# A change to a kernel

A Trainium2 kernel in raw Bass. Each change is traced through the code before it is run; then its result is given, and at the end why.

## The inputs

From the reference program:

~~~python
D_MODEL = 1024
BATCH = 1
SEQ = 256
DEPTH = 2
MLA_HEADS = 4
MLA_NOPE = 128
MLA_ROPE = 64
MLA_V = 128
MLA_Q_RANK = 384
MLA_KV_RANK = 256
ROPE_THETA = 10000.0
DIFF_HEADS = 4
DIFF_QK = 64
DIFF_V = 2 * DIFF_QK
MIX_WIDTH = MLA_HEADS * MLA_V + DIFF_HEADS * DIFF_V
IN_SIZES = (MLA_Q_RANK, MLA_KV_RANK, MLA_ROPE,
            DIFF_HEADS * 2 * DIFF_QK, DIFF_HEADS * 2 * DIFF_QK, DIFF_HEADS * DIFF_V)
IN_COLS = MLA_Q_RANK + MLA_KV_RANK + MLA_ROPE + 3 * DIFF_HEADS * 2 * DIFF_QK
NUM_BUCKETS = 32
MAX_DISTANCE = 128
D_FF_DENSE = 2816
N_EXPERTS = 8
TOP_K = 2
D_FF_EXPERT = 3584
N_DENSE = (DEPTH + 1) // 2
N_MOE = DEPTH // 2
DN_ALPHA = (2 * DEPTH) ** 0.25
DN_BETA = (8 * DEPTH) ** -0.25
BLOCK_Q = 128
PLE_DIM = 256
N_EVEN = (DEPTH + 1) // 2
N_ODD = DEPTH // 2
RG_WIDTH = 512
RG_BLOCKS = 8
RG_BLOCK = RG_WIDTH // RG_BLOCKS
RG_CONV = 4
RG_C = 8.0
ML_HEADS = 4
ML_HEAD_DIM = 128
ML_WIDTH = ML_HEADS * ML_HEAD_DIM
ML_CONV = 4
ML_CHUNK = 64
AT_HEADS = 16
def setup_inputs(seed=0):
    out = dict(first_inputs(seed))
    for name, value in second_inputs(seed + 1).items():
        if name != "x":
            out[name + "_2"] = value
    return out
def setup_inputs(seed=0):
    import zlib
    import numpy as np
    out = dict(_drawn_inputs(seed))
    spreads = {}
    factors = {'mla_q_norm': 8.0,
     'mla_kv_norm': 8.0,
     'diff_lambda': 2.745,
     'diff_norm': 6.262,
     'norm_ple_2': 5.795,
     'rg_b_a_2': 8.0,
     'rg_b_x_2': 8.0,
     'ml_conv_b_2': 7.6,
     'at_q_norm_2': 8.0,
     'at_k_norm_2': 8.0,
     'at_sinks_2': 52.279,
     'ff_conv_b_2': 4.494}
    for name, (base, spread) in spreads.items():
        noise = np.random.default_rng([zlib.crc32(name.encode()), seed]).standard_normal(out[name].shape)
        drawn = base * np.exp(spread * noise) if base else spread * noise
        out[name] = __import__('jax').numpy.asarray(drawn.astype(out[name].dtype))
    for name, factor in factors.items():
        out[name] = (out[name] * factor).astype(out[name].dtype)
    return out
~~~

## The kernel

This version passes the check below. Parts that the changes do not touch are left out, as marked.

~~~python
import math
from contextlib import ExitStack
import numpy as np
import concourse.bass as bass
from concourse import mybir
ALU = mybir.AluOpType
ACT = mybir.ActivationFunctionType
F = mybir.dt.float32
I32 = mybir.dt.int32
FR = mybir.dt.float32r
AX = mybir.AxisListType.X
MUL, ADD, SUB, MAX, MIN = ALU.mult, ALU.add, ALU.subtract, ALU.max, ALU.min
P = 128
CAP = 128
NP = 256 // CAP
NS = 3
NX = 4
# ... lines 18 to 31 left out
def offsets(table):
    at, out = 0, {}
# ... lines 34 to 49 left out
    put("iota", np.tile(np.arange(256), (P, 1)))
# ... lines 51 to 88 left out
    def tick(self, *names):
        self.n += self.step
        self.name(*names)
        return self.sem, self.step
# ... lines 93 to 95 left out
    def of(self, name):
        return self.sem, (self.known.get(name, self.step) if self.draft else self.known[name])
    def last(self):
        return self.sem, self.n
# ... lines 100 to 103 left out
    def add(self, name, src, shape, by="cols", ring=NS):
# ... lines 105 to 184 left out
def build(nc, d, out):
    known, draft = {}, bass.Bass()
    dd = {name: draft.dram_tensor(f"d_{name}", x.shape, x.dtype, kind="Internal").ap() for name, x in d.items()}
    for nc_, d_, out_ in ((draft, dd, draft.dram_tensor("d_out", out.shape, F, kind="Internal").ap()), (nc, d, out)):
        with ExitStack() as ctx:
            program(nc_, ctx, d_, out_, known, nc_ is draft)
class Side:
    def __init__(self, sig, tag, w, slots):
        self.pe, self.act, self.dve, self.pool = (sig(f"{x}_done{tag}") for x in ("pe", "act", "dve", "pool"))
        self.w_hi, self.w_lo = sig(f"w_hi{tag}"), sig(f"w_lo{tag}")
        self.landed = [sig(f"w_landed{tag}{i}", 16) for i in range(slots)]
        self.w = w
        self.hi_at = self.lo_at = self.dma_at = 0
def program(nc, ctx, d, out, known, draft):
    T, V, A, G, Y = nc.tensor, nc.vector, nc.scalar, nc.gpsimd, nc.sync
    def sb(name, shape, dt=F):
        return ctx.enter_context(nc.sbuf_tensor(name, shape, dt))
    def sig(name, step=1):
        return Sig(ctx.enter_context(nc.semaphore(name)), step, known.setdefault(name, {}), draft)
    coff, cn = offsets(CONSTS)
    soff, sn = offsets(SMALLS)
    CT = sb("consts", [P, cn])
    SM = sb("smalls", [P, sn])
    X = sb("X", [P, 2, 1024])
    XT = sb("XT", [P, 8, 256])
    LG = sb("LG", [P, 2, 1024])
    RAW = sb("raw", [P, NS, 2048])
    WH = sb("wh", [P, NU, 1024], FR)
    WL = sb("wl", [P, NU, 1024], FR)
    XH = sb("xh", [P, 8, 256], FR)
    XL = sb("xl", [P, 8, 256], FR)
    YH = sb("yh", [P, 5, 256], FR)
    YL = sb("yl", [P, 5, 256], FR)
    Tz = sb("Tz", [P, 4, 256])
    CS = sb("CS", [P, 2, 256])
    SC = sb("SC", [P, 1024])
    AR = sb("arena", [P, AREA])
# ... lines 222 to 227 stand in the diff
    YHf = YH[:, 0:4, :].rearrange("p a b -> p (a b)")
    YLf = YL[:, 0:4, :].rearrange("p a b -> p (a b)")
    main = Side(sig, "", all_loads(d), NS + NX)
    more = Side(sig, "_again", again_loads(d), NS + NX)
    pe, act, dve, pool = main.pe, main.act, main.dve, main.pool
# ... lines 233 to 238 stand in the diff
        return CT[:, o:o + n]
    def S(name):
        o, n = soff[name]
        return SM[:, o:o + n]
    ident, ones = C("ident"), C("ones")[:, 0:128]
    def ar(o, *shape):
        n = int(np.prod(shape))
        assert o + n <= AREA
        w = AR[:, o:o + n]
        if len(shape) == 2:
            return w.rearrange("p (a b) -> p a b", a=shape[0])
        return w
    def flat(x):
        return x.rearrange("p a b -> p (a b)")
# ... lines 253 to 263 left out
        by, emptied[b] = emptied[b], []
# ... lines 265 to 289 left out
        _, (a, b), by, _, _, _ = s.w.loads[m]
# ... lines 291 to 296 left out
        _, (a, b), by, _, _, _ = s.w.loads[m]
# ... lines 298 to 309 left out
    def hi_to(s, n, end=None):
        while s.hi_at < min(n, len(s.w.units) if end is None else end):
# ... lines 312 to 317 left out
            A.activation(unit(s, i)[0], raw_half(s, i), ACT.Copy).then_inc(*s.w_hi.tick(i))
            s.hi_at += 1
    def lo_to(s, n, end=None):
        while s.lo_at < min(n, len(s.w.units) if end is None else end):
# ... lines 322 to 324 left out
            V.tensor_tensor(lo, raw_half(s, i), hi.bitcast(F), SUB).then_inc(*s.w_lo.tick(i))
# ... lines 326 to 338 left out
        T.matmul(ps, x[0], w[0], start=first, stop=False)
        T.matmul(ps, x[0], w[1], start=False, stop=False)
        return T.matmul(ps, x[1], w[0], start=False, stop=last)
# ... lines 342 to 347 left out
    def act_x(st, c):
        A.activation(XH[:, 2 * c:2 * c + 2, :], XT[:, 2 * c:2 * c + 2, :], ACT.Copy).then_inc(*act.tick(f"{st}.xh{c}"))
    def dve_x(st, c):
        V.wait_ge(*act.of(f"{st}.xh{c}"))
        V.tensor_tensor(XL[:, 2 * c:2 * c + 2, :], XT[:, 2 * c:2 * c + 2, :], XH[:, 2 * c:2 * c + 2, :].bitcast(F),
                        SUB).then_inc(*dve.tick(f"{st}.x{c}"))
# ... lines 354 to 361 left out
    def act_turned(st, ab, t, k, scale, bias):
        o, i, sc = XT[:, k, t * P:(t + 1) * P], pair(ab[t])[:, k * P:(k + 1) * P], scale[:, k:k + 1]
        if bias is None:
            A.activation(o, i, ACT.Copy, scale=sc).then_inc(*act.tick(f"{st}.k{t}"))
        else:
            A.activation(o, i, ACT.Identity, scale=sc, bias=bias[:, k:k + 1]).then_inc(*act.tick(f"{st}.k{t}"))
    def act_keep0(st, ab, scale, bias):
# ... lines 369 to 372 left out
        for b in range(2):
            if b == 0:
                A.wait_ge(*act.last())
            A.activation(XH[:, 4 * b:4 * b + 4, 0:P], XT[:, 4 * b:4 * b + 4, 0:P], ACT.Copy).then_inc(*act.tick(f"{st}.h0"))
    def act_keep1(st, ab, scale, bias):
        def high(c):
            A.activation(XH[:, 2 * c:2 * c + 2, P:256], XT[:, 2 * c:2 * c + 2, P:256], ACT.Copy).then_inc(*act.tick(f"{st}.h1{c}"))
# ... lines 380 to 388 left out
    def dve_keep(st, ab, scale, bias):
# ... lines 390 to 396 left out
        for c in range(4):
            s = slice(2 * c, 2 * c + 2)
            V.wait_ge(*act.of(f"{st}.h1{c}"))
            V.tensor_tensor(XL[:, s, :], XT[:, s, :], XH[:, s, :].bitcast(F), SUB).then_inc(*dve.tick(f"{st}.x{c}"))
    def rsqrt(y, val, x1, hv):
        V.wait_ge(*dve.last())
        V.tensor_scalar(x1.bitcast(I32), val.bitcast(I32), 1, None, ALU.logical_shift_right).then_inc(*dve.tick())
        V.wait_ge(*dve.last())
        V.tensor_scalar(y.bitcast(I32), x1.bitcast(I32), -1.0, float(0x5F3759DF), MUL, ADD).then_inc(*dve.tick())
# ... lines 406 to 426 left out
    def dve_scales(name, i, w, inv_n, eps, at=256):
# ... lines 428 to 441 left out
    def scales_at(w, at=256):
# ... lines 443 to 450 left out
    def dve_soft(st, u, L, bias_ap, scale, ps, W, sink=None):
# ... lines 452 to 460 left out
        V.tensor_reduce(nm, L, AX, MAX, negate=True).then_inc(*dve.tick(f"{st}.m{u}"))
# ... lines 462 to 504 left out
    def dve_ln_z(st, Z, t):
        _, mv, y, _, _, _, _, _ = norm_tiles(t)
        V.tensor_scalar(half(Z, t, 0), half(Z, t, 0), mv[:, 0:1], y, SUB, MUL).then_inc(*dve.tick(f"{st}.z{t}0"))
# ... lines 508 to 510 left out
        A.activation(half(Z, t, 1), half(Z, t, 1), ACT.Identity, scale=y, bias=nb).then_inc(*act.tick(f"{st}.z{t}1"))
    def pool_ln(st, Z, n, when):
        G.wait_ge(*ln_in.of(("ln", n)))
        G.wait_ge(*dve.of(when))
        for t in range(2):
            G.tensor_tensor(X[:, t, :], Z[:, t, :], LG[:, 0, :], MUL).then_inc(*pool.tick())
            G.wait_ge(*pool.last())
            G.tensor_tensor(X[:, t, :], X[:, t, :], LG[:, 1, :], ADD).then_inc(*pool.tick(f"{st}.X{t}"))
    def act_load_ln(n, before):
        l, which = n // 2, n % 2 + 1
# ... lines 521 to 528 left out
        A.activation(half(Z, t, h), half(X, t, h), ACT.Square, scale=1.0 / 32, accum_out=ss[:, h:h + 1]
                     ).then_inc(*act.tick(f"{st}.sq{t}"))
# ... lines 531 to 536 left out
    def act_vector(name, i, dst):
        A.wait_ge(*pe.of(f"{name}.v"))
        A.activation(dst, pair(i), ACT.Copy).then_inc(*act.tick(f"{name}.v"))
    def dve_gain(st, Z, t, b, rows):
        V.tensor_tensor(half(Z, t, b), half(X, t, b), rows[:, b * 512:(b + 1) * 512], MUL).then_inc(*dve.tick(f"{st}.z{t}{b}"))
# ... lines 542 to 549 left out
    def act_rows(st, banks, t, b):
        A.wait_ge(*pe.of(f"{st}.T{t}{b}"))
        A.activation(XH[:, 4 * b:4 * b + 4, t * P:(t + 1) * P], heads(bk(banks[t][b]), 4), ACT.Copy).then_inc(*act.tick(f"{st}.h{t}{b}"))
# ... lines 553 to 557 left out
    def act_mean_square(st, junk, t, b, ready):
        _, _, _, _, _, _, ss, _ = norm_tiles(t)
        A.wait_ge(*dve.of(ready))
        A.activation(junk, half(X, t, b), ACT.Square, scale=1.0 / 32, accum_out=ss[:, b:b + 1]).then_inc(*act.tick(f"{st}.ms"))
# ... lines 562 to 578 left out
    def dve_rows_norm(st, banks, Z, rows, src, ready, early):
        def join(t, b):
            for s, name in ready(t, b):
                V.wait_ge(*s.of(name))
            V.tensor_tensor(half(X, t, b), half(X, t, b), src(t, b), ADD).then_inc(*dve.tick(f"{st}.a{t}{b}"))
# ... lines 584 to 916 left out
    def act_mixer(l):
# ... lines 918 to 998 left out
        for t in range(2):
            A.activation(VM[:, t, :], bk(4 + t), ACT.Copy, scale=scales_at(2)[:, t, 1:2]).then_inc(*act.tick(f"{st}.vM"))
# ... lines 1001 to 1008 left out
        def values(t, b):
            A.wait_ge(*pe.of(f"{st}.aav{t}"))
            A.activation(XH[:, 0:4, t * P:(t + 1) * P], heads(bk(b), 4), ACT.Copy).then_inc(*act.tick(f"{st}.ah{t}"))
# ... lines 1012 to 1020 left out
    def dve_mixer(l, xr):
# ... lines 1022 to 1024 left out
        def maximum(name, pe_name, u, L, ps, scale, mask):
# ... lines 1026 to 1029 left out
            V.tensor_reduce(nm, L, AX, MAX, negate=True).then_inc(*dve.tick(f"{st}.{name}"))
# ... lines 1031 to 1052 left out
        V.wait_ge(*consts_in.of("all"))
# ... lines 1054 to 1062 left out
        V.tensor_tensor(LAM[:, 4:5], LAM[:, 3:4], LAM[:, 2:3], SUB).then_inc(*dve.tick())
# ... lines 1064 to 1067 left out
        V.tensor_copy(flat(DK[:, 0:2, :]), bk(2)).then_inc(*dve.tick(f"{st}.dk0"))
# ... lines 1069 to 1089 left out
        V.tensor_tensor(KRT, bk(6)[:, 256:512], C("cos1"), MUL).then_inc(*dve.tick(f"{st}.krt"))
# ... lines 1091 to 1099 left out
        V.tensor_copy(flat(DPT[1][:, 0:2, :]), bk(0)).then_inc(*dve.tick(f"{st}.dPT1"))
# ... lines 1101 to 1111 left out
        def turned(t):
            V.wait_ge(*act.of(f"{st}.dh{t}"))
            V.scalar_tensor_tensor(XL[:, 4:8, t * P:(t + 1) * P], heads(bk(2 + t), 4), DNL,
                                   XH[:, 4:8, t * P:(t + 1) * P].bitcast(F), MUL, SUB).then_inc(*dve.tick(f"{st}.d{t}"))
# ... lines 1116 to 1119 left out
        V.tensor_tensor(QR, heads(pair(3), 4), C("cos1").unsqueeze(1).to_broadcast([P, 4, 256]), MUL).then_inc(*dve.tick(f"{st}.qR"))
        V.wait_ge(*pe.of(f"{st}.uk"))
        V.wait_ge(*act.of(f"{st}.kr"))
        V.tensor_tensor(KT, heads(pair(0), 4), KS.unsqueeze(1).to_broadcast([P, 4, 256]), MUL).then_inc(*dve.tick(f"{st}.kT"))
# ... lines 1124 to 1131 left out
        def normal(t):
# ... lines 1133 to 1136 left out
            V.tensor_tensor(AE[t], AE[t], r.unsqueeze(2).to_broadcast([P, 4, P * (t + 1)]), MUL).then_inc(*dve.tick(f"{st}.aE{t}"))
# ... lines 1138 to 1145 left out
        def values(t, b):
            V.wait_ge(*act.of(f"{st}.ah{t}"))
            s = slice(t * P, (t + 1) * P)
            V.tensor_tensor(XL[:, 0:4, s], heads(bk(b), 4), XH[:, 0:4, s].bitcast(F), SUB).then_inc(*dve.tick(f"{st}.a{t}"))
        values(0, 6)
        V.wait_ge(*pe.of(f"{st}.aT1"))
        V.tensor_copy(flat(APT[1][:, 0:2, :]), bk(0)).then_inc(*dve.tick(f"{st}.aPT1"))
# ... lines 1153 to 1157 left out
    def pool_bias():
        G.wait_ge(*dve.of("bias.r4"))
        G.dma_start(d["scratch"], R4[0:4, :]).then_inc(*tz_in.tick("r4"))
        base = d["scratch"]
        G.wait_ge(*tz_in.of("r4"))
        G.dma_start(CC, bass.AP(tensor=base.tensor, offset=base.offset, ap=[[1, P], [384, 4], [1, 256]])
                    ).then_inc(*tz_in.tick("tz"))
# ... lines 1165 to 1196 left out
        last = [(j, c) for j in range(nj - tail, nj) for c in range(2)]
# ... lines 1198 to 1217 left out
    def act_hidden_hi(st, j):
# ... lines 1219 to 1222 left out
        A.activation(hh, h, ACT.Copy).then_inc(*act.tick(f"{st}.hh{j}"))
    def dve_hidden(st, j, gu):
        h, q, _, hh, hl = ffn_tiles(j)
        V.wait_ge(*act.of(f"{st}.g{j}"))
        if st != "f0":
            V.tensor_tensor(heads(q, 2), heads(q, 2), RB.unsqueeze(1).to_broadcast([P, 2, 256]), MUL).then_inc(*dve.tick())
# ... lines 1229 to 1232 left out
        V.tensor_tensor(hl, h, hh.bitcast(F), SUB).then_inc(*dve.tick(f"{st}.hl{j}"))
# ... lines 1234 to 1259 left out
    def act_factor(st):
        A.wait_ge(*pe.of(f"{st}.rb"))
        A.activation(RB, bk(0)[:, 0:256], ACT.Copy).then_inc(*act.tick(f"{st}.rb"))
# ... lines 1263 to 1317 left out
    def dve_log1p(dst, e, s, q, steps=()):
# ... lines 1319 to 1326 left out
        yield
        V.tensor_scalar(dst, q, 2.0 / 19, 2.0 / 17, MUL, ADD).then_inc(*dve.tick())
        for n in (15, 13, 11, 9, 7, 5, 3, 1):
# ... lines 1330 to 1333 left out
            if n in steps:
                yield
# ... lines 1336 to 1338 left out
    def act_params():
        A.wait_ge(*dve.of("par.s"))
        A.activation(PW1, PW2, ACT.Exp).then_inc(*act.tick("par.e"))
    def dve_params():
        dve_min_abs(PW2, S("lam"))
        dve.name("par.s")
        V.wait_ge(*act.of("par.e"))
        for _ in dve_log1p(NSP, PW1, PW2, PW3):
            pass
        V.tensor_scalar(PW1, S("lam"), -1.0, 0.0, MUL, MAX).then_inc(*dve.tick())
        V.wait_ge(*dve.last())
# ... lines 1350 to 1355 stand in the diff
        V.tensor_scalar(HBO, S("bin")[:, 20:24], 0.5, None, MUL).then_inc(*dve.tick())
        for n in range(2):
            V.tensor_scalar(DIF[:, 4 * n:4 * n + 4], ident[0:4, 0:4], S("bif")[0:4, n:n + 1], None, MUL
                            ).then_inc(*dve.tick("par"))
    def act_trig():
# ... lines 1361 to 1363 left out
    def dve_trig():
        V.wait_ge(*pos_in.of("all"))
        V.tensor_copy(AN, POS[:, :]).then_inc(*dve.tick())
        V.wait_ge(*dve.last())
        V.tensor_scalar(AN, AN, C("invf"), None, MUL).then_inc(*dve.tick())
# ... lines 1369 to 1385 left out
    ACC = ar(0, 2, 1024)
    HT = [ar(2048 + 512 * b, 512) for b in range(2)]
    TH = [ar(3072 + 512 * b, 512) for b in range(2)]
    SE, GC8 = ar(4096, 2, CAP), ar(4352, 8)
    XE = [x.rearrange("p a b -> p (a b)")[:, 0:8 * CAP].rearrange("p (k c) -> p k c", k=8) for x in XX]
    YE = [x.rearrange("p a b -> p (a b)")[:, 1024:2048] for x in XX]
    ST = [x[:, 4, :] for x in YY]
    HH = [[x[:, k * 512:(k + 1) * 512] for x in (YHf, YLf)] for k in range(2)]
# ... lines 1394 to 1399 stand in the diff
        for t in range(2):
            T.wait_ge(*act.of(f"m1ln.k{t}"))
            if t:
                T.wait_ge(*dve.of("m1ln.k1"))
            for k in range(8):
                i = T.matmul(ps[:, t * 8:(t + 1) * 8], XT[:, k, t * P:(t + 1) * P], S("router")[:, k * 8:(k + 1) * 8],
                             start=k == 0, stop=k == 7)
        i.then_inc(*pe.tick("mo.lg"))
        drained(2, (dve, "mo.lg"))
        hold_clock(2 + 1, 4)
        ps = claim(2)
        T.wait_ge(*dve.of("mo.msk"))
        T.matmul(ps[:, 0:8], C("tri"), RMSK[:, 0:8], start=True, stop=True)
        T.matmul(ps[:, 8:16], C("tri"), RMSK[:, 8:16], start=True, stop=False)
        T.matmul(ps[:, 8:16], ones, RMSK[:, 0:8], start=False, stop=True).then_inc(*pe.tick("mo.pos"))
        ps = claim(0)
        T.matmul(ps[:, 0:8], ones, RMSK[:, 0:8], start=True, stop=False)
        T.matmul(ps[:, 0:8], ones, RMSK[:, 8:16], start=False, stop=True).then_inc(*pe.tick("mo.sum"))
        drained(0, (dve, "mo.sum"))
        drained(2, (dve, "mo.pos"))
        hold_clock(3, 3)
    def act_router():
        for t in range(2):
            A.wait_ge(*dve.of(f"m1ln.X{t}"))
            A.activation(ACC[:, t, :], X[:, t, :], ACT.Copy, scale=ALPHA).then_inc(*act.tick(f"mo.acc{t}"))
        A.wait_ge(*dve.of("mo.df"))
        A.activation(RSM[:, 2:4], RSM[:, 0:2], ACT.Exp).then_inc(*act.tick("mo.e"))
    def dve_router():
        ps = pair(2)
        V.wait_ge(*pe.of("mo.lg"))
        V.tensor_copy(RL, ps[:, 0:16]).then_inc(*dve.tick("mo.lg"))
        V.wait_ge(*dve.last())
        g4 = GTT.rearrange("p (t e j) -> p t e j", t=2, e=8)
        e4 = EQ.rearrange("p (t e j) -> p t e j", t=2, e=8)
        rl = RL.rearrange("p (t e) -> p t e", t=2)
        lj, le = rl.unsqueeze(2).to_broadcast([P, 2, 8, 8]), rl.unsqueeze(3).to_broadcast([P, 2, 8, 8])
        V.tensor_tensor(e4, lj, le, ALU.is_equal).then_inc(*dve.tick())
        V.tensor_tensor(g4, lj, le, ALU.is_gt).then_inc(*dve.tick())
        V.wait_ge(*dve.last())
        V.tensor_tensor(e4, e4, C("tri8").rearrange("p (e j) -> p e j", e=8).unsqueeze(1).to_broadcast([P, 2, 8, 8]), MUL
# ... lines 1440 to 1443 left out
        V.tensor_reduce(RRANK, GTT.rearrange("p (n j) -> p n j", j=8), AX, ADD).then_inc(*dve.tick("mo.rank"))
        V.wait_ge(*dve.last())
        V.tensor_scalar(RMSK, RRANK, 2.0, None, ALU.is_lt).then_inc(*dve.tick("mo.msk"))
        for t in range(2):
            V.max(T8[:, t * 8:(t + 1) * 8], RL[:, t * 8:(t + 1) * 8]).then_inc(*dve.tick("mo.t8"))
        V.wait_ge(*dve.last())
        tv = T8.rearrange("p (t e) -> p t e", t=2)
        V.tensor_tensor(RSM[:, 0:2], tv[:, :, 1], tv[:, :, 0], SUB).then_inc(*dve.tick("mo.df"))
        V.wait_ge(*pe.of("mo.pos"))
        V.tensor_copy(RPOS, ps[:, 0:16]).then_inc(*dve.tick("mo.pos"))
        V.wait_ge(*dve.last())
    def dve_gates():
        V.wait_ge(*act.of("mo.e"))
        V.tensor_scalar(RSM[:, 4:6], RSM[:, 2:4], 1.0, None, ADD).then_inc(*dve.tick())
        V.wait_ge(*dve.last())
        V.reciprocal(RSM[:, 4:6], RSM[:, 4:6]).then_inc(*dve.tick())
        V.wait_ge(*dve.last())
        V.tensor_tensor(RSM[:, 6:8], RSM[:, 4:6], RSM[:, 2:4], MUL).then_inc(*dve.tick())
        V.tensor_scalar(RGATE, RRANK, 0.0, None, ALU.is_equal).then_inc(*dve.tick())
        V.tensor_scalar(RS2, RRANK, 1.0, None, ALU.is_equal).then_inc(*dve.tick())
        V.wait_ge(*dve.last())
        for t in range(2):
            r = slice(t * 8, (t + 1) * 8)
            V.tensor_scalar(RGATE[:, r], RGATE[:, r], RSM[:, 4 + t:5 + t], None, MUL).then_inc(*dve.tick())
            V.wait_ge(*dve.last())
            V.scalar_tensor_tensor(RGATE[:, r], RS2[:, r], RSM[:, 6 + t:7 + t], RGATE[:, r], MUL, ADD).then_inc(*dve.tick("mo.gate"))
        V.wait_ge(*pe.of("mo.sum"))
        V.tensor_reduce(RSM[:, 8:9], pair(0)[:, 0:8], AX, MAX).then_inc(*dve.tick("mo.sum"))
        V.wait_ge(*dve.last())
# ... lines 1473 to 1488 stand in the diff
                T.transpose(MB[:, t * P:(t + 1) * P], SE[:, t, :], ident)
            for t in range(2):
                i = T.matmul(MB[:, 256:257], SE[:, t, :], RGATE[:, t * 8 + e:t * 8 + e + 1], start=t == 0, stop=t == 1)
            i.then_inc(*s.pe.tick(f"st{e}"))
            mb[:] = [(s.act, f"st{e}")]
        def gather(e, b):
# ... lines 1495 to 1504 stand in the diff
        def scatter(e, n):
            t, h = n // 2, n % 2
            to = scatter_bank(e, n)
            T.wait_ge(*s.dve.of(f"y{e}.{h}"))
            if e < 7:
                take_mb()
            for z in range(2):
                i = T.matmul(to, ST[e % 2][:, t * P:(t + 1) * P], YE[z][:, h * 512:(h + 1) * 512], start=z == 0, stop=z == 1)
# ... lines 1513 to 1515 left out
        def turn(e, j):
# ... lines 1517 to 1520 left out
            for c in range(4):
                i = T.transpose(TB[:, c * P:(c + 1) * P], HT[k][:, c * P:(c + 1) * P], ident)
            i.then_inc(*s.pe.tick(f"ht{e}.{j}"))
        def product(e, j, m):
            for n in range(2):
                if (j, m) == (0, 0):
                    T.wait_ge(*s.dve.of(f"xe{e}.{n}"))
                for c, u in enumerate(s.w.un[f"{'gu'[m]}{e}.{j}.{n}"]):
                    w = unit(s, u)
                    T.wait_ge(*s.w_lo.of(u))
                    for k in range(2):
                        kk = 4 * n + 2 * c + k
                        i = step_b(GU[(e + j) % 2][m], tuple(x[:, kk, :] for x in XE), tuple(q[:, k, :] for q in w), kk == 0, kk == 7)
                    i.then_inc(*s.pe.tick(("unit", u), f"{'gu'[m]}{e}.{j}"))
# ... lines 1535 to 1541 stand in the diff
                    T.wait_ge(*s.w_lo.of(u))
                    for h in range(2):
                        i = step_b(YB[h], tuple(x[:, o:o + P] for x in HH[(e + j) % 2]),
                                   tuple(q[:, 0, h * 512:(h + 1) * 512] for q in w), (j, n, c) == (0, 0, 0), (j, n, c) == (6, 1, 1))
                    i.then_inc(*s.pe.tick(("unit", u), f"down{e}.{j}"))
# ... lines 1547 to 1549 left out
        T.wait_ge(*s.dve.of("sel0"))
        gather(0, 0)
        gather(0, 1)
        for e in range(8):
            for j in range(7):
# ... lines 1555 to 1573 stand in the diff
            down(e, 5)
            turn(e, 6)
            if e < 7:
                gather(e + 1, 1)
            down(e, 6)
# ... lines 1579 to 1582 left out
    def act_experts(s):
        end = s.w.moe_end[1]
        def prepared(e):
            A.wait_ge(*s.pe.of(f"st{e}"))
            A.activation(ST[e % 2], MB[:, 0:256], ACT.Copy).then_inc(*s.act.tick())
            A.activation(GC8[:, e:e + 1], MB[:, 256:257], ACT.Copy).then_inc(*s.act.tick(f"st{e}"))
        def gathered(e, b):
            A.wait_ge(*s.pe.of(f"xe{e}.{b}"))
            A.activation(XE[0][:, 4 * b:4 * b + 4, :], gather_bank(e, b).rearrange("p (k c) -> p k c", k=4), ACT.Copy
                         ).then_inc(*s.act.tick(f"xe{e}.{b}"))
        def turned(e, j):
            A.wait_ge(*s.pe.of(f"ht{e}.{j}"))
            A.activation(HH[(e + j) % 2][0], TB, ACT.Copy).then_inc(*s.act.tick(f"hh{e}.{j}"))
        def silu(e, j):
            A.wait_ge(*s.pe.of(f"g{e}.{j}"))
            A.activation(TH[(e + j) % 2], GU[(e + j) % 2][0], ACT.Silu).then_inc(*s.act.tick(f"g{e}.{j}"))
        gathered(0, 0)
        gathered(0, 1)
        for e in range(8):
# ... lines 1602 to 1608 stand in the diff
                if s is main and (e, j) == (1, 3):
# ... lines 1610 to 1616 stand in the diff
                gathered(e + 1, 0)
            hi_to(s, s.w.un[f"d{e}.5.1"][1] + NU, end)
            turned(e, 6)
            if e < 7:
# ... lines 1621 to 1632 stand in the diff
                n, io = t * 8 + e, C("iota")[:, o:o + CAP]
                V.tensor_scalar(SE[:, t, :], io, RPOS[:, n:n + 1], RMSK[:, n:n + 1], ALU.is_equal, MUL
                                ).then_inc(*s.dve.tick(f"sel{e}"))
        def gathered(e, b):
            V.wait_ge(*s.act.of(f"xe{e}.{b}"))
            V.tensor_tensor(XE[1][:, 4 * b:4 * b + 4, :], gather_bank(e, b).rearrange("p (k c) -> p k c", k=4),
                            XE[0][:, 4 * b:4 * b + 4, :].bitcast(F), SUB).then_inc(*s.dve.tick(f"xe{e}.{b}"))
        def turned(e, j):
            V.wait_ge(*s.act.of(f"hh{e}.{j}"))
            V.tensor_tensor(HH[(e + j) % 2][1], TB, HH[(e + j) % 2][0].bitcast(F), SUB).then_inc(*s.dve.tick(f"hl{e}.{j}"))
# ... lines 1643 to 1648 stand in the diff
                                   ).then_inc(*s.dve.tick(f"h{e}.{j}"))
        def scattered(e, n):
# ... lines 1651 to 1661 stand in the diff
        gathered(0, 0)
        gathered(0, 1)
        for e in range(8):
            for j in range(7):
# ... lines 1666 to 1678 stand in the diff
            if e < 7:
                gathered(e + 1, 0)
            lo_to(s, s.w.un[f"d{e}.5.1"][1] + NU, end)
            turned(e, 6)
# ... lines 1683 to 1689 stand in the diff
        for n in range(4):
            scattered(7, n)
        s.dve.name("end")
    second = {}
    def read_flag(eng):
        eng.wait_ge(*dve.of("mo.flag"))
        second[eng.engine] = eng.value_load(FL[0:1, 1:2])
    def again(eng, body):
        eng.wait_ge(*dve.of("end"))
        with eng.If(second[eng.engine] == 1):
            body()
            eng.wait_ge(*more.dve.of("end"))
    N2 = SC[:, 0:48].rearrange("p (t n) -> p t n", t=2)
    NM0, NM0D = flat(XT[:, 0:4, :]), ar(2048, 2, 128)
# ... lines 1704 to 1737 left out
    def dve_out():
        var, y, x1, hv, v = (N2[:, :, n] for n in (13, 14, 15, 16, 20))
        for t in range(2):
            stats = norm_tiles(t)[0]
            for h in range(2):
                V.bn_stats(stats[:, h, :], half(ACC, t, h)).then_inc(*dve.tick())
# ... lines 1744 to 1752 left out
        for t, h in ((0, 0), (0, 1), (1, 0), (1, 1)):
            c = slice(h * 512, (h + 1) * 512)
            x = half(X, t, h)
            V.scalar_tensor_tensor(x, half(ACC, t, h), N2[:, t, 12:13], LG[:, 0, c], SUB, MUL).then_inc(*dve.tick())
            V.wait_ge(*dve.last())
            V.scalar_tensor_tensor(x, x, N2[:, t, 14:15], LG[:, 1, c], MUL, ADD).then_inc(*dve.tick(f"moln.X{t}{h}"))
# ... lines 1759 to 1768 left out
        for t in range(2):
            V.tensor_scalar(NM0D[:, t, :], ident, N2[:, t, 14:15], None, MUL).then_inc(*dve.tick("nm0.d"))
# ... lines 1771 to 1785 left out
    def pe_hybrid():
# ... lines 1787 to 1794 left out
        def gate_inputs():
            ps, wif = claim(1), S("wif").rearrange("p (k n) -> p k n", k=8)
            T.wait_ge(*dve.of("par"))
# ... lines 1798 to 1904 left out
    def act_hybrid():
# ... lines 1906 to 1950 left out
        A.activation(flat(XC), flat(AA), ACT.Square).then_inc(*act.tick("hy.a2"))
# ... lines 1952 to 1962 left out
        A.activation(flat(TR), flat(TR), ACT.Sqrt, scale=-1.0).then_inc(*act.tick("hy.sqrt"))
# ... lines 1964 to 1966 left out
        A.activation(flat(GZ), flat(GR), ACT.Square, scale=math.sqrt(0.044715)).then_inc(*act.tick("hy.g2"))
        hi_to(main, u0 + 18)
        A.wait_ge(*dve.of("hy.gin"))
        A.activation(flat(GZ), flat(GZ), ACT.Tanh, scale=GELU_C).then_inc(*act.tick("hy.gt"))
        hi_to(main, u0 + 20)
        for c in range(2):
            A.wait_ge(*dve.of("hy.rg"))
            A.activation(YH[:, 2 * c:2 * c + 2, :], MT[:, 2 * c:2 * c + 2, :], ACT.Copy).then_inc(*act.tick(f"hyo.xh{c}"))
        A.wait_ge(*pe.of("hy.T0"))
        A.activation(HP[0], heads(pair(3)[:, 0:512], 4), ACT.Copy).then_inc(*act.tick("hy.p0"))
        A.wait_ge(*pe.of("hy.T1"))
        A.activation(HP[1][:, 2:4, :], heads(pair(2), 4)[:, 2:4, :], ACT.Copy).then_inc(*act.tick("hy.p1"))
# ... lines 1979 to 2000 left out
    def dve_hybrid():
# ... lines 2002 to 2017 left out
        def weigh_in(t):
# ... lines 2019 to 2022 left out
            V.tensor_tensor(HL[t][:, :, 0:W], heads(pair(1 - t)[:, 0:4 * W], 4),
                            C("maskM")[:, 256 - W:256].unsqueeze(1).to_broadcast([P, 4, W]), ADD).then_inc(*dve.tick(f"hy.b{t}"))
# ... lines 2025 to 2031 left out
        def divisors():
            for t in range(2):
                V.tensor_reduce(DN[:, 4 * t:4 * t + 4], HL[t][:, :, 0:P * (t + 1)], AX, ADD).then_inc(*dve.tick())
# ... lines 2035 to 2289 left out
    def act_window():
# ... lines 2291 to 2307 left out
        def turned(u):
            A.wait_ge(*pe.of(f"wi.T{u}"))
            w = 512 // (P * (u % 2 + 1))
            for i, b in enumerate(PT_BANKS[u]):
                A.activation(flat(WP[u % 4][:, w * i:w * i + w, :]), bk(b), ACT.Copy).then_inc(*act.tick(f"wi.pt{u}"))
# ... lines 2313 to 2325 left out
        for t in range(2):
            A.activation(WV[:, t, :], bk(t)[:, 0:256], ACT.Copy, scale=RR[:, t:t + 1]).then_inc(*act.tick("wi.v"))
# ... lines 2328 to 2357 left out
    def dve_window():
# ... lines 2359 to 2386 left out
        def masked(u):
# ... lines 2388 to 2392 left out
            for i, b in enumerate(LG_BANKS[u]):
                if t:
                    V.tensor_tensor(L[:, 2 * i:2 * i + 2, :], heads(bk(b), 2),
                                    C("maskW").unsqueeze(1).to_broadcast([P, 2, W]), ADD).then_inc(*dve.tick(f"wi.l{u}"))
# ... lines 2397 to 2400 left out
        def maxima(u):
# ... lines 2402 to 2406 left out
            V.tensor_reduce(x, L, AX, MAX, negate=True).then_inc(*dve.tick())
# ... lines 2408 to 2495 left out
    def pe_ple(l, turn):
# ... lines 2497 to 2511 left out
        for t in range(2):
            drained(p[t], (dve, f"{st}.X{t}1"))
# ... lines 2514 to 2522 left out
        A.activation(half(TG, t, h), res(PLE_O[l], t, h), ACT.Tanh, scale=NH[:, t:t + 1]).then_inc(*act.tick(f"{st}.t{t}{h}"))
    def dve_ple(l, t, h):
# ... lines 2525 to 2530 left out
        V.scalar_tensor_tensor(half(X, t, h), half(TG, t, h), 0.5, half(X, t, h), MUL, ADD
                               ).then_inc(*dve.tick(f"{st}.X{t}{h}"))
# ... lines 2533 to 2537 left out
    def of(sem, st):
        return lambda t, h: [(sem, f"{st}{t}{h}")]
# ... lines 2540 to 2569 left out
    def scalar_program():
        A.dma_start(XT[:, :, :], d["xT"].rearrange("(k p) n -> p k n", p=P)).then_inc(*x_in.tick("all"))
        A.dma_start(CT[:, :], d["consts"]).then_inc(*consts_in.tick())
        A.dma_start(SM[:, :], d["smalls"]).then_inc(*consts_in.tick("all"))
        A.dma_start(X[:, :, :], d["x"].rearrange("(t p) n -> p t n", p=P)).then_inc(*res_in.tick("all"))
        A.dma_start(POS[:, :], d["positions"].partition_broadcast(P)).then_inc(*pos_in.tick("all"))
        A.dma_start(BV[:, :], d["b_v"].partition_broadcast(P)).then_inc(*b_v_in.tick("all"))
        act_load_ln(0, [])
        A.wait_ge(*x_in.of("all"))
# ... lines 2579 to 2617 left out
    def vector_program():
# ... lines 2619 to 2625 left out
        dve_norm_x("f0ln", ar(4096, 2, 1024), (0, 3), S("g20"), S("b20"), bank(F0_Y),
                   lambda t, h: [(pe, f"f0.y{t}{h}"), (pool, f"m0ln.X{t}")])
# ... lines 2628 to 2630 left out
        again(V, lambda: dve_experts(more, CAP))
        dve_out()
        dve_hybrid()
        for l in range(2):
# ... lines 2635 to 2646 left out
            if l == 0:
                Z = ar(2048, 2, 1024)
                V.wait_ge(*act.of("nm1.v"))
                for t in range(2):
                    for h in range(2):
                        dve_ple(0, t, h)
                        V.wait_ge(*dve.last())
                        dve_gain("nm1", Z, t, h, flat(Tz))
                for t in range(2):
                    for b in range(2):
                        dve_rows("nm1", NM1, t, b)
                dve_window()
        for t in range(2):
            for h in range(2):
                dve_ple(1, t, h)
# ... lines 2662 to 2668 stand in the diff
        load_to(main, main.w.moe_end[0])
        again(Y, lambda: load_to(more, len(more.w.loads)))
        load_to(main, len(main.w.loads))
        for t in range(2):
            for h in range(2):
                Y.wait_ge(*dve.of(f"p1.X{t}{h}"))
                Y.dma_start(out[t * P:(t + 1) * P, h * 512:(h + 1) * 512], half(X, t, h)).then_inc(*out_done.tick("all"))
        Y.wait_ge(*out_done.of("all"))
# ... lines 2677 to 2777 left out
~~~

## The check

Each version is built for the chip and then run in the instruction-level simulator with its race detector on. The run must end, and the outputs must be finite and agree with the reference within bounds. A version can fail by a data race, a semaphore race, a deadlock, NaN or inf, wrong values, a read of memory that it has not written, or a refusal by the build. The simulator fills memory that was never written with NaN and refuses most reads of bytes that still belong to an earlier tile.

## Change 1, to the kernel above

~~~diff
--- before.py
+++ after.py
@@ -222,6 +222,9 @@
     POS = sb("pos", [P, 256], I32)
     BV = sb("bv", [P, 512])
     FL = sb("flag", [P, 8], I32)
+    IDX = sb("idx", [P, 8], I32)
+    XD = nc.dram_tensor("token_rows", (1536, 1024), F, kind="Internal").ap()
+    YD = nc.dram_tensor("expert_rows", (896, 1024), F, kind="Internal").ap()
     PSM = ctx.enter_context(nc.psum_tensor("psum", [P, 8, 512], F))
     XX, YY, CK = (XH, XL), (YH, YL), (YH[:, 3:5, :], YL[:, 3:5, :])
     MT = XT
@@ -233,6 +236,7 @@
     un = main.w.un
     x_in, consts_in, pos_in = sig("xT_landed", 16), sig("consts_landed", 16), sig("pos_landed", 16)
     b_v_in = sig("bv_landed", 16)
+    filled, sent, rows_in, rows_out, back_in = (sig(f"{x}_landed", 16) for x in ("fill", "sent", "rows_in", "rows_out", "back"))
     res_in, ln_in, tz_in, out_done = sig("x_landed", 16), sig("ln_landed", 16), sig("tz_landed", 16), sig("out_landed", 16)
     def C(name):
         o, n = coff[name]
@@ -1350,6 +1354,9 @@
         V.tensor_tensor(NSP, NSP, PW1, ADD).then_inc(*dve.tick())
         V.wait_ge(*dve.last())
         V.tensor_scalar(NSP, NSP, -4.0, None, MUL).then_inc(*dve.tick())
+        V.tensor_tensor(GTT, ident, C("iota")[:, 0:128], MUL).then_inc(*dve.tick())
+        V.wait_ge(*dve.last())
+        V.tensor_reduce(PIX, GTT, AX, ADD).then_inc(*dve.tick("par.pix"))
         V.tensor_scalar(HBA, S("rba"), 0.5, None, MUL).then_inc(*dve.tick())
         V.tensor_scalar(HBX, S("rbx"), 0.5, None, MUL).then_inc(*dve.tick())
         V.tensor_scalar(HMN, S("mnorm"), 0.5, None, MUL).then_inc(*dve.tick())
@@ -1394,6 +1401,9 @@
     GU = [[PSM[:, 2 * k + m, :] for m in range(2)] for k in range(2)]
     YB, TB, MB = [PSM[:, 4 + h, :] for h in range(2)], PSM[:, 6, :], PSM[:, 7, :]
     RL, RPOS, RMSK, RGATE, RRANK, RS2 = (SC[:, 512 + 16 * n:528 + 16 * n] for n in range(6))
+    PIX, GEFF = SC[:, 1016:1017], SC[:, 908:912]
+    XS, YS, G0 = flat(XT[:, 0:4, :]), flat(XT[:, 4:8, :]), ar(4608, 1024)
+    BACK = [G0, XS, YS, G0]
     T8, GTT, EQ, RSM = SC[:, 608:624], SC[:, 640:768], SC[:, 768:896], SC[:, 896:920]
     def pe_router():
         ps = claim(2)
@@ -1473,16 +1483,75 @@
         V.tensor_scalar(RSM[:, 9:10], RSM[:, 8:9], float(CAP), None, ALU.is_gt).then_inc(*dve.tick())
         V.wait_ge(*dve.last())
         V.tensor_copy(FL[:, 1:2], RSM[:, 9:10]).then_inc(*dve.tick("mo.flag"))
+    def dve_places():
+        def each(x):
+            return x.rearrange("p (r t e) -> p r t e", r=2, t=2)
+        kept, at, both, row = EQ[:, 0:16], EQ[:, 16:32], EQ[:, 32:64], EQ[:, 64:96]
+        back, in7, to, in8, spare = (EQ[:, 96 + 4 * n:100 + 4 * n] for n in range(5))
+        te = "p (t e) -> p t e"
+        V.tensor_scalar(kept, RPOS, float(CAP), None, ALU.is_lt).then_inc(*dve.tick())
+        V.scalar_tensor_tensor(at.rearrange(te, t=2), C("iota")[:, 0:8].unsqueeze(1).to_broadcast([P, 2, 8]), 128.0,
+                               RPOS.rearrange(te, t=2), MUL, ADD).then_inc(*dve.tick())
+        V.tensor_scalar(spare, C("iota")[:, 0:4], 128.0, 1024.0, MUL, ADD).then_inc(*dve.tick())
+        V.wait_ge(*dve.last())
+        for r in range(2):
+            V.scalar_tensor_tensor(both[:, 16 * r:16 * r + 16], RRANK, float(r), kept, ALU.is_equal, MUL).then_inc(*dve.tick())
+        V.tensor_scalar(spare, spare, PIX, None, ADD).then_inc(*dve.tick())
+        V.wait_ge(*dve.last())
+        for r in range(2):
+            V.tensor_tensor(row[:, 16 * r:16 * r + 16], both[:, 16 * r:16 * r + 16], at, MUL).then_inc(*dve.tick())
+        V.wait_ge(*dve.last())
+        yield
+        rt = "p (r t) -> p r t"
+        for x, y, n in ((back, row, 7), (in7, both, 7), (to, row, 8), (in8, both, 8)):
+            V.tensor_reduce(x.rearrange(rt, r=2), each(y)[:, :, :, 0:n], AX, ADD).then_inc(*dve.tick())
+        V.wait_ge(*dve.last())
+        V.tensor_tensor(in8, in8, spare, MUL).then_inc(*dve.tick())
+        V.tensor_tensor(to, to, spare, ADD).then_inc(*dve.tick())
+        V.tensor_tensor(GEFF, in7, RSM[:, 4:8], MUL).then_inc(*dve.tick("mo.geff"))
+        V.wait_ge(*dve.last())
+        V.tensor_tensor(to, to, in8, SUB).then_inc(*dve.tick())
+        V.wait_ge(*dve.last())
+        V.tensor_copy(IDX[:, 0:4], to).then_inc(*dve.tick())
+        V.tensor_copy(IDX[:, 4:8], back).then_inc(*dve.tick("mo.idx"))
+    def pool_rows():
+        G.dma_start(XD[0:1024, :].rearrange("(a n) m -> a n m", a=4), d["x"].unsqueeze(0).to_broadcast([4, 256, 1024])
+                    ).then_inc(*filled.tick("all"))
+    def pool_experts():
+        G.wait_ge(*filled.of("all"))
+        G.wait_ge(*dve.of("mo.idx"))
+        for n in range(4):
+            G.indirect_dma_start(out=XD, out_offset=bass.IndirectOffsetOnAxis(ap=IDX[:, n:n + 1], axis=0),
+                                 in_=X[:, n % 2, :], in_offset=None).then_inc(*sent.tick("all"))
+        G.wait_ge(*sent.of("all"))
+        for e in range(1, 8):
+            if e > 1:
+                G.wait_ge(*pe.of(f"xe{e - 1}.1"))
+            G.dma_start(XS, XD[128 * e:128 * e + 128, :]).then_inc(*rows_in.tick(e))
+            G.wait_ge(*act.of(f"y{e - 1}.1"))
+            G.dma_start(YD[128 * e - 128:128 * e, :], YS).then_inc(*rows_out.tick(e - 1))
+        G.wait_ge(*rows_out.of(6))
+        for n in range(4):
+            if n == 1:
+                G.wait_ge(*pe.of("xe7.1"))
+            if n == 3:
+                G.wait_ge(*dve.of("back0"))
+            G.indirect_dma_start(out=BACK[n], out_offset=None, in_=YD,
+                                 in_offset=bass.IndirectOffsetOnAxis(ap=IDX[:, 4 + n:5 + n], axis=0)
+                                 ).then_inc(*back_in.tick(n))
     def gather_bank(e, b):
         return YB[1] if (e, b) == (0, 1) else MB
     def scatter_bank(e, n):
         return bk(n) if e == 7 else MB
+    def by_matrix(s, e):
+        return s is more or e == 7
     def pe_experts(s):
         mb = []
         def take_mb():
             for z, name in mb:
                 T.wait_ge(*z.of(name))
         def prepare(e):
+            T.wait_ge(*dve.of("mo.gate"))
             T.wait_ge(*s.dve.of(f"sel{e}"))
             take_mb()
             for t in range(2):
@@ -1495,10 +1564,15 @@
             to = gather_bank(e, b)
             if to is MB:
                 take_mb()
-            for k in range(4):
-                for t in range(2):
-                    i = T.matmul(to[:, k * CAP:(k + 1) * CAP], X[:, t, (4 * b + k) * P:(4 * b + k + 1) * P], SE[:, t, :],
-                                 start=t == 0, stop=t == 1)
+            if s is main and e:
+                T.wait_ge(*rows_in.of(e))
+                for k in range(4):
+                    i = T.transpose(to[:, k * CAP:(k + 1) * CAP], XS[:, (4 * b + k) * P:(4 * b + k + 1) * P], ident)
+            else:
+                for k in range(4):
+                    for t in range(2):
+                        i = T.matmul(to[:, k * CAP:(k + 1) * CAP], X[:, t, (4 * b + k) * P:(4 * b + k + 1) * P], SE[:, t, :],
+                                     start=t == 0, stop=t == 1)
             i.then_inc(*s.pe.tick(f"xe{e}.{b}"))
             if to is MB:
                 mb[:] = [(s.dve, f"xe{e}.{b}")]
@@ -1535,7 +1609,7 @@
         def down(e, j):
             T.wait_ge(*s.dve.of(f"hl{e}.{j}"))
             if j == 0 and e > 0:
-                T.wait_ge(*s.dve.of(f"y{e - 1}.1"))
+                T.wait_ge(*(s.dve if by_matrix(s, e - 1) else s.act).of(f"y{e - 1}.1"))
             for n in range(2):
                 for c, u in enumerate(s.w.un[f"d{e}.{j}.{n}"]):
                     w, o = unit(s, u), (2 * n + c) * P
@@ -1555,19 +1629,18 @@
                 if (e, j) > (0, 1):
                     T.wait_ge(*s.dve.of(f"h{e}.{j - 2}" if j > 1 else f"h{e - 1}.{j + 5}"))
                 product(e, j, 0)
-                if (e, j) == (0, 0):
-                    T.wait_ge(*dve.of("mo.gate"))
+                if (e, j) == (0, 0) and by_matrix(s, 0):
                     prepare(0)
                 if j:
                     turn(e, j - 1)
-                if e > 0 and j in (1, 2):
+                if e > 0 and j in (1, 2) and by_matrix(s, e - 1):
                     scatter(e - 1, 2 * j - 2)
                 product(e, j, 1)
-                if e > 0 and j in (1, 2):
+                if e > 0 and j in (1, 2) and by_matrix(s, e - 1):
                     scatter(e - 1, 2 * j - 1)
                 if 0 < j < 6:
                     down(e, j - 1)
-                if j == 4 and e < 7:
+                if j == 4 and e < 7 and by_matrix(s, e + 1):
                     prepare(e + 1)
             if e < 7:
                 gather(e + 1, 0)
@@ -1602,7 +1675,7 @@
             for j in range(7):
                 hi_to(s, s.w.un[f"g{e}.{j}.1"][1] + NU, end)
                 silu(e, j)
-                if (e, j) == (0, 0):
+                if (e, j) == (0, 0) and by_matrix(s, 0):
                     prepared(0)
                 if j:
                     turned(e, j - 1)
@@ -1610,7 +1683,7 @@
                     read_flag(A)
                     act_load_ln(3, [(dve, "m1ln.X1")])
                 hi_to(s, s.w.un[f"u{e}.{j}.1"][1] + NU, end)
-                if j == 4 and e < 7:
+                if j == 4 and e < 7 and by_matrix(s, e + 1):
                     hi_to(s, s.w.un[f"d{e}.{j - 1}.1"][1] + NU, end)
                     prepared(e + 1)
             if e < 7:
@@ -1621,12 +1694,17 @@
                 gathered(e + 1, 1)
             hi_to(s, s.w.un[f"d{e}.6.1"][1] + NU, end)
             A.wait_ge(*s.pe.of(f"down{e}.6"))
+            if not by_matrix(s, e) and e > 0:
+                A.wait_ge(*rows_out.of(e - 1))
             for h in range(2):
-                A.activation(YE[0][:, h * 512:(h + 1) * 512], YB[h], ACT.Copy).then_inc(*s.act.tick(f"y{e}.{h}"))
+                y = YE[0] if by_matrix(s, e) else YS
+                A.activation(y[:, h * 512:(h + 1) * 512], YB[h], ACT.Copy).then_inc(*s.act.tick(f"y{e}.{h}"))
     def dve_experts(s, o):
         end = s.w.moe_end[1]
         def select(e):
-            if e > 0:
+            if s is main and e:
+                V.wait_ge(*pe.of("xe0.1"))
+            elif e > 0:
                 V.wait_ge(*s.pe.of(f"xe{e - 1}.1"))
                 V.wait_ge(*s.pe.of(f"st{e - 1}"))
             for t in range(2):
@@ -1643,6 +1721,9 @@
         def hidden(e, j):
             V.wait_ge(*s.pe.of(f"u{e}.{j}"))
             V.wait_ge(*s.act.of(f"g{e}.{j}"))
+            if not by_matrix(s, e):
+                V.tensor_tensor(HT[(e + j) % 2], TH[(e + j) % 2], GU[(e + j) % 2][1], MUL).then_inc(*s.dve.tick(f"h{e}.{j}"))
+                return
             if j == 0:
                 V.wait_ge(*s.act.of(f"st{e}"))
             V.scalar_tensor_tensor(HT[(e + j) % 2], TH[(e + j) % 2], GC8[:, e:e + 1], GU[(e + j) % 2][1], MUL, MUL
@@ -1651,11 +1732,19 @@
             t, h = n // 2, n % 2
             a = ACC[:, t, h * 512:(h + 1) * 512]
             V.wait_ge(*s.pe.of(f"sc{e}.{n}"))
-            if e > 0:
+            if s is main:
+                V.wait_ge(*dve.of(f"back{2 + t}"))
+            elif e > 0:
                 V.wait_ge(*s.dve.of(f"sc{e - 1}.{n}"))
-            elif s is main:
-                V.wait_ge(*act.of(f"mo.acc{t}"))
             V.tensor_tensor(a, a, scatter_bank(e, n), ADD).then_inc(*s.dve.tick(f"sc{e}.{n}"))
+        def returned(n):
+            t = n % 2
+            V.wait_ge(*back_in.of(n))
+            V.wait_ge(*act.of(f"mo.acc{t}"))
+            if n > 1:
+                V.wait_ge(*dve.of(f"back{n - 2}"))
+            V.scalar_tensor_tensor(ACC[:, t, :], BACK[n], GEFF[:, n:n + 1], ACC[:, t, :], MUL, ADD).then_inc(*dve.tick(f"back{n}"))
+        places = dve_places()
         select(0)
         if s is main:
             dve_gates()
@@ -1666,13 +1755,17 @@
                 lo_to(s, s.w.un[f"g{e}.{j}.1"][1] + NU, end)
                 if j:
                     turned(e, j - 1)
-                if e > 0 and j in (1, 2):
+                if e > 0 and j in (1, 2) and by_matrix(s, e - 1):
                     scattered(e - 1, 2 * j - 2)
                 lo_to(s, s.w.un[f"u{e}.{j}.1"][1] + NU, end)
                 hidden(e, j)
-                if e > 0 and j in (1, 2):
+                if e > 0 and j in (1, 2) and by_matrix(s, e - 1):
                     scattered(e - 1, 2 * j - 1)
-                if j == 3 and e < 7:
+                if s is main and e == 0 and j in (1, 2):
+                    next(places, None)
+                if s is main and e == 7 and 1 < j < 6:
+                    returned(j - 2)
+                if j == 3 and e < 7 and by_matrix(s, e + 1):
                     select(e + 1)
                 if s is main and (e, j) == (1, 3):
                     read_flag(V)
@@ -1683,7 +1776,7 @@
             if e < 7:
                 gathered(e + 1, 1)
             lo_to(s, s.w.un[f"d{e}.6.1"][1] + NU, end)
-            for h in range(2):
+            for h in range(2 if by_matrix(s, e) else 0):
                 V.wait_ge(*s.act.of(f"y{e}.{h}"))
                 V.tensor_tensor(YE[1][:, h * 512:(h + 1) * 512], YB[h], YE[0][:, h * 512:(h + 1) * 512].bitcast(F), SUB
                                 ).then_inc(*s.dve.tick(f"y{e}.{h}"))
@@ -2662,7 +2755,9 @@
     def gpsimd_program():
         pool_bias()
         pool_ln("m0ln", ar(0, 2, 1024), 0, "f0.hl0")
+        pool_rows()
         pool_ln("f0ln", ar(4096, 2, 1024), 1, "f0ln.x3")
+        pool_experts()
     def sync_program():
         load_to(main, main.w.ld["g2.0.0"])
         read_flag(Y)
~~~

### Trace

1. The hunks in order.
 - New SBUF `IDX`, and DRAM `XD` (1536 rows) and `YD` (896 rows).
 - Five DMA semaphores: `filled, sent, rows_in, rows_out, back_in`, one each.
 - `dve_params` now writes `GTT` and `PIX`.
 - Aliases: `PIX` = SC[1016], `GEFF` = SC[908:912], `XS`/`YS` = the halves of XT, `G0` = arena 4608:5632, and `BACK = [G0, XS, YS, G0]`.
 - `dve_places` fills IDX. `pool_rows` and `pool_experts` move rows by DMA. `by_matrix` is true for `more` and for e = 7.
 - `pe_experts`: gathers for e > 0 in main become transposes of XS. `prepare`, `scatter` and the wait in `down` become conditional.
 - `act_experts`: for e < 7 in main the results go to YS.
 - `dve_experts`: `select`, `hidden`, `scattered` and `y` are changed, and `returned` and `places` are added.
 - The gpsimd program calls the two new functions.

2. Index arithmetic. `n = 2r + t`, `at = 128e + RPOS`, and `both` is rank r and RPOS < 128. The destination is `to = row + spare - in8*spare`. A kept token goes to row 128e+pos (at most 1023). A dropped one goes to 1024+128n+p (at most 1535). For `back` only e < 7 counts, so rows run to 895, and an absent token reads row 0 with `GEFF` 0. `RSM[:, 4:8]` holds the first gates at 4:6 and the second at 6:8, which is the (r, t) order. The arithmetic holds.

3. Scratch columns. Inside EQ the names end at 96+20 = 116 of 128. GEFF is RSM columns 12 to 15, while the printed code uses RSM 0 to 9. Each dependent DVE step in `dve_places` has `V.wait_ge(*dve.last())` before it. `next(places, None)` at e = 0, j = 1 stops at the yield, and j = 2 finishes it with `mo.idx`. PIX must be written before this and survive; the call site of `dve_params` and most other SC users are left out, so that stays open but shows no fault.

4. Is every XD row read written? The fill writes rows 0 to 1023 from `d["x"]`, and `G.wait_ge(*filled.of("all"))` precedes the scatter. The four scatters share `sent`, but the only wait is for all 64, so no subset can satisfy it. Their rows are distinct. YD gets rows 128(e-1) to 128e for e = 1 to 7, all 896, before `G.wait_ge(*rows_out.of(6))`. No unwritten row is read.

5. XS reuse. At e = 1 the load follows `sent`, which follows `mo.idx`, which follows the router's reads of XT through `mo.lg`. At e = 2 the load waits for `pe.of("xe1.1")`, the last transpose from XS. At e = 7 it waits for `xe6.1`. PE waits `rows_in.of(e)` before gather b = 0. Load e+1 is issued only after PE has seen load e, so one DMA at a time uses `rows_in`, and value 16e is unambiguous. This closes.

6. YS reuse. ACT for e > 0 executes `A.wait_ge(*rows_out.of(e - 1))` before it overwrites YS. Store e waits `act.of("y{e}.1")`, which lies after that wait, so `rows_out` too has one DMA in flight. Could it be a cycle? Pool at e = 7 waits xe6.1, loads, then waits y6.1. ACT needs rows_out(5), stored in Pool's trip e = 6, whose wait y5.1 ended earlier. The gather for expert e needs Pool past y{e-2}.1, which ACT issues before expert e-1 begins. There is no cycle.

7. Changed PSUM waits. `down(e, 0)` now waits `s.act` y{e-1}.1 when only ACT read YB, which covers both halves. `take_mb` still holds the DVE name of the last MB gather. The `mo.gate` wait moved into `prepare`; the bank 0 read by `mo.sum` is covered, because `product(0,0,0)` waits `xe0.0`, which DVE issues after `dve_gates`. `select(7)` waits `xe0.1`, the last SE reader in main. The banks hold up.

8. `hidden` for e < 7 multiplies without the gate, and `returned` applies GEFF. Expert 7 keeps GC8 and its matrix scatter. `scattered(7, n)` waits `back{2+t}`, so ACC accumulates in order. The first `returned` calls wait `mo.acc{t}`. The `more` pass keeps the matrix form and starts after `dve.of("end")`.

9. The return loop: how many DMAs can be in flight on `back_in`? Pool issues n = 0 (16) and at n = 1 waits `pe.of("xe7.1")`. PE issues gather(7,1) before `down(6,6)`, and Pool has already passed rows_out(6), which needs y6.1, which needs down6.6. So that wait is already met and holds nothing. n = 1 (32) and n = 2 (48) have nothing between them. Only n = 3 waits, for `dve.of("back0")`.

10. So DMAs 0, 1 and 2 are in flight together on one semaphore, while DVE runs `V.wait_ge(*back_in.of(n))` with thresholds 16 and 32. The Trainium skill's DMA page says that a DMA's sixteen increments come from engines that finish independently. It also says that two DMAs in flight sharing one semaphore can let the wait for the first pass before its data has landed, and asks for one semaphore per in-flight slot. DMA 1's early increments can therefore complete the 16 that `returned(0)` waits for. Does the common Pool queue rescue this? The same page says two DMAs through the same engine are not ordered in completion. Nothing else orders them: DVE's `back0` is awaited only for n = 3.

11. The same holds for `back_in.of(1)` = 32, reachable with DMA 2's increments. At n = 3 the issue waits for back0, not for back1 or back2, so `of(2)` = 48 can also be met with DMA 3's. By contrast the printed weight loads use a semaphore per slot, `landed = [sig(...) for i in range(slots)]`, and `tz_in` is waited on between its two DMAs.

12. Consequence for data: if the wait passes early, DVE reads G0 while the gather is still writing it, a data race that follows from the semaphore fault. DVE's read of G0 is safe from the gather at n = 3 by back0, XS is safe by xe7.1, and YS by rows_out(6).

13. Operands: transposes read fp32 XS and fp32 `ident` into PSUM, IDX is int32 in SBUF, and Pool touches no PSUM. G0 ends at 5632, below the 6144 that the f0ln tile already reaches. No build refusal is seen.

14. Weighing. Addresses, ring order and banks close. The fault found is the shared `back_in` with intermediate waits at 16, 32 and 48 and up to three gathers pending; it stands on every schedule as an unordered increment. The forecast is a semaphore race at `returned(0)`. The remaining doubt is whether the detector treats gathers on one Pool queue as ordered.

Verdict before the run: it fails with a semaphore race (chance of passing: 22 in 100).

### Result

The version failed with a semaphore race.

~~~text
SemaphoreRace: DVE (I-21908) waits for semaphore $134 back_landed >= 16, which can be met by Pool (I-31412) (incremented it to 16) and also by Pool (I-31419) (incremented it to 48): on hardware the wait may pass after either.
~~~

## Trying a fix

Step 10 found it: gathers 0 and 2 raise `back_landed` to the message's 16 and 48, and `returned(0)` waits for 16. Step 11 covers thresholds 32 and 48. The repair gives each gather its own semaphore, which leaves the gathers free to overlap.

~~~diff
--- before.py
+++ after.py
@@ -237,5 +237,6 @@
     x_in, consts_in, pos_in = sig("xT_landed", 16), sig("consts_landed", 16), sig("pos_landed", 16)
     b_v_in = sig("bv_landed", 16)
-    filled, sent, rows_in, rows_out, back_in = (sig(f"{x}_landed", 16) for x in ("fill", "sent", "rows_in", "rows_out", "back"))
+    filled, sent, rows_in, rows_out = (sig(f"{x}_landed", 16) for x in ("fill", "sent", "rows_in", "rows_out"))
+    back_in = [sig(f"back_landed{n}", 16) for n in range(4)]
     res_in, ln_in, tz_in, out_done = sig("x_landed", 16), sig("ln_landed", 16), sig("tz_landed", 16), sig("out_landed", 16)
     def C(name):
@@ -1539,5 +1540,5 @@
             G.indirect_dma_start(out=BACK[n], out_offset=None, in_=YD,
                                  in_offset=bass.IndirectOffsetOnAxis(ap=IDX[:, 4 + n:5 + n], axis=0)
-                                 ).then_inc(*back_in.tick(n))
+                                 ).then_inc(*back_in[n].tick("all"))
     def gather_bank(e, b):
         return YB[1] if (e, b) == (0, 1) else MB
@@ -1740,5 +1741,5 @@
         def returned(n):
             t = n % 2
-            V.wait_ge(*back_in.of(n))
+            V.wait_ge(*back_in[n].of("all"))
             V.wait_ge(*act.of(f"mo.acc{t}"))
             if n > 1:
~~~

Each of the four semaphores receives one increment of 16 from one gather, so no other DMA can meet its wait. Three more semaphores are taken; the message numbers the old one 134, which likely leaves room below 256. `sent`, `rows_in` and `rows_out` already have ordered or final waits. The remaining risk is a fault that the first one hid, such as left-out users of SC, XT or the arena. Chance of passing: 80 in 100.

The patched version passed the check.

The run confirms that one semaphore per gather clears the reported race and that no second fault stopped the check; the patched version was not run on a chip. The patch cures the fault: each wait in `returned` can be met by its own gather alone. It adds no order and gives up no overlap, at the price of three more semaphores. The printed code shows no other place to mend.

## Why change 1 failed

A wait must be meetable only by the increments that it counts. The sixteen increments of one DMA come from engines that finish independently, so those of a later gather in flight can fill the count; the DMA page of the Trainium skill asks for one semaphore per in-flight slot. Before the change no gather stood here: each expert's result reached `ACC` through `scattered`, which waited for PE's `sc` count.

The fault could also show on a chip: that page reports stale data on trn2 from a shared semaphore, so `returned(0)` could read `G0` too early.

The trace in hindsight. The forecast before the run was right, for the real cause. Step 9 decided it by showing that the wait before n = 1 is already met, and step 10 tied that to the thresholds; both hold. Step 10 spoke of gather 1 filling the count, while the message names the increment to 48, which by the order of the ticks is gather 2's, by the same mechanism.

The result settles step 14's doubt: the checker does not treat gathers issued by Pool as completing in order. Step 7 calls `xe0.1` the last reader of `SE` in main. `prepare(7)` reads `SE` later, but only after `sel7`; `xe0.1` is the last reader before `select(7)`, so the wait is enough. Step 3 left the `dve_params` call site and other `SC` users open, as unprinted; the patched version keeps those lines and passed.

To carry over. When several DMAs on one semaphore each have a consumer waiting at an intermediate multiple of 16, check that each later DMA is issued only after the earlier wait has passed, or only after the DMAs which that wait counts have landed. Sharing a Pool queue supplies neither order. One wait for the total of all of them, as on `sent`, needs no such order.
